# A change to a kernel

A Trainium2 kernel in raw Bass. Each change is traced through the code before it is run; then its result is given, and at the end why.

## The inputs

From the reference program:

~~~python
D_MODEL = 1024
BATCH = 1
SEQ = 256
DEPTH = 1
POOL_WINDOWS = (2, 4, 8, 16)
POOL_GROUPS = len(POOL_WINDOWS)
POOL_GROUP_DIM = D_MODEL // 8
POOL_WIDTH = POOL_GROUPS * POOL_GROUP_DIM
DN_HEAD_DIM = 128
DN_HEADS = D_MODEL // 128
DN_WIDTH = DN_HEADS * DN_HEAD_DIM
CONV_WIDTH = 4
CHUNK = 64
FFN_HIDDEN = ((8 * D_MODEL // 3) + 127) // 128 * 128
N_SUBLAYERS = 3
RMS_EPS = 1e-6
L2_EPS = 1e-6
MIX_IN_SIZES = (POOL_WIDTH, DN_WIDTH, DN_WIDTH, DN_WIDTH, DN_WIDTH, DN_HEADS, DN_HEADS, D_MODEL, D_MODEL)
MIX_IN_WIDTH = int(sum(MIX_IN_SIZES))
MIX_IN_SPLITS = tuple(int(s) for s in np.cumsum(MIX_IN_SIZES)[:-1])
DEPTH_2 = 2
N_ATTN_HEADS = 8
ATTN_HEAD_DIM = 64
ATTN_WIDTH = N_ATTN_HEADS * ATTN_HEAD_DIM
MOBA_BLOCK = 256
MOBA_TOPK = 3
Q_CHUNK = 16
CONV_WIDTH_2 = 512
CONV_K = 3
N_BRANCH = 2
SPLIT_SIZES = (ATTN_WIDTH, ATTN_WIDTH, ATTN_WIDTH, CONV_WIDTH_2, CONV_WIDTH_2, CONV_WIDTH_2, D_MODEL, D_MODEL)
IN_COLS = sum(SPLIT_SIZES)
PEER_HEADS = 8
def setup_inputs(seed=0):
    out = dict(first_inputs(seed))
    for name, value in second_inputs(seed + 1).items():
        if name != "x":
            out[name + "_2"] = value
    return out
def setup_inputs(seed=0):
    import zlib
    import numpy as np
    out = dict(_drawn_inputs(seed))
    spreads = {}
    factors = {'ada_b': 2.9, 'dn_norm_g': 3.818, 'norm2_g_2': 2.827, 'final_g_2': 2.902}
    for name, (base, spread) in spreads.items():
        noise = np.random.default_rng([zlib.crc32(name.encode()), seed]).standard_normal(out[name].shape)
        drawn = base * np.exp(spread * noise) if base else spread * noise
        out[name] = __import__('jax').numpy.asarray(drawn.astype(out[name].dtype))
    for name, factor in factors.items():
        out[name] = (out[name] * factor).astype(out[name].dtype)
    return out
~~~

## The kernel

This version passes the check below. Parts that the changes do not touch are left out, as marked.

~~~python
from contextlib import ExitStack
import numpy as np
import concourse.bass as bass
from concourse import mybir
ALU = mybir.AluOpType
ACT = mybir.ActivationFunctionType
F32 = mybir.dt.float32
F32R = mybir.dt.float32r
BF16 = mybir.dt.bfloat16
U32 = mybir.dt.uint32
AX = mybir.AxisListType.X
P = 128
T = 256
TT = T // P
D = 1024
DT = D // P
# ... lines 17 to 19 left out
NPOOL = len(POOL_WINDOWS)
PADP = 16
# ... lines 22 to 26 left out
LAYERS = 2
# ... lines 28 to 35 left out
UNIT = 1024
# ... lines 37 to 47 left out
U_L2 = U_FFN2 + N_FFN
O_QK, O_V, O_REST, O_AP, O_CP, O_OUT, O_WQ, O_SK, O_PEER = 0, 8, 12, 40, 44, 48, 56, 72, 74
N_L2 = O_PEER + 2 * NKEYS
N_UNITS = U_L2 + LAYERS * N_L2
# ... lines 52 to 58 stand in the diff
def _layout():
    at = 0
    for name, n in (("c", 8), ("c2", 8), ("ada_b", N_ADA1), ("b_ada2", LAYERS * N_ADA2), ("norm_g", 24),
                    ("final_g", 8), ("conv_w", CONV * 24), ("pool_scale", 4), ("dn_g", 1), ("a_log", 8),
# ... lines 63 to 66 left out
N_PAR = _layout()
# ... lines 68 to 77 left out
def _layout2():
    at = 0
    for name, n in (("upto", 128), ("future", 128), ("levels", LEVELS * 128), ("inv_count", NPOOL * T),
# ... lines 81 to 84 left out
N_K2 = _layout2()
N_SMALLW = 8 * 16 + NPOOL * 128
ARENA = T * NKEYS
K2_AT = ARENA - N_K2 - N_SMALLW
EXTRA = 3328
def build(nc, weights, ada_weights, params, const1, const2, smallw, out):
    with ExitStack() as ctx:
        def sb(name, shape, dt=F32):
            return ctx.enter_context(nc.sbuf_tensor(name, shape, dt))
        sems = {}
        def sem(name):
            if name not in sems:
                sems[name] = ctx.enter_context(nc.semaphore(name))
            return sems[name]
        ring = sb("ring", [P, RING, UNIT])
        x_t = sb("x_t", [P, DT, T])
        w_hi = sb("w_hi", [P, 2, UNIT], F32R)
        w_lo = sb("w_lo", [P, 2, UNIT], F32R)
        h_hi = sb("h_hi", [P, DT, T], F32R)
        h_lo = sb("h_lo", [P, DT, T], F32R)
        act_hi = sb("act_hi", [P, 2, T], F32R)
        act_lo = sb("act_lo", [P, 2, T], F32R)
        arena = sb("arena", [P, ARENA])
        extra = sb("extra", [P, EXTRA])
        par = sb("par", [P, N_PAR])
        k1 = sb("k1", [P, N_K1])
        mod = sb("mod", [P, N_ADA1 + LAYERS * N_ADA2])
        nscale = sb("nscale", [P, 7 * 8])
# ... lines 113 to 115 left out
        acc = ctx.enter_context(nc.psum_tensor("acc", [P, 4, 512], F32))
        st = ctx.enter_context(nc.psum_tensor("st", [P, 4, 512], F32))
        acc_t = acc[:, :, :].rearrange("p b (u t) -> p (b u) t", u=2)
        def pc(name, i=0, n=None):
            at, size = _COLS[name]
            return par[:, at + i:at + i + (size - i if n is None else n)]
# ... lines 122 to 136 left out
        upto, future = k2c("upto"), k2c("future")
# ... lines 138 to 140 left out
        sw_at = K2_AT + N_K2
# ... lines 142 to 146 left out
        ada_ring = ar(ARENA // 2, ADA_RING, UNIT)
# ... lines 148 to 150 left out
        nh = ar(23816, DT, T)
# ... lines 152 to 209 left out
        experts = arena[:, :].rearrange("p (n t) -> p n t", t=T)
        half1 = ARENA // 2
        qq = ar(0, 16, T)
# ... lines 213 to 232 left out
        ada_landed = [sem(f"ada_landed{s}") for s in range(ADA_RING)]
        ada_taken = sem("ada_taken")
        ada_piece = sem("ada_piece")
        ada_diag = sem("ada_diag")
# ... lines 237 to 239 left out
        def landed_count(u, i=None, per=0):
            assert per % RING == 0
            n = 16 * (u // RING + 1)
            return n if i is None else i * (16 * (per // RING)) + n
        def plus(i, per, n):
            return n if i is None else i * per + n
        stage_done = sem("stage_done")
        def stage(eng, n):
            eng.drain().then_inc(stage_done, 1)
            eng.wait_ge(stage_done, 4 * n)
# ... lines 250 to 257 left out
        ST = {}
# ... lines 259 to 264 left out
        def quarter(banks, r):
            return banks[:, r // 2, (r % 2) * T:(r % 2) * T + T]
        def shift1(s):
            return mod[:, 24 * s:24 * s + 8]
        def scale1(s):
            return mod[:, 24 * s + 8:24 * s + 16]
        def gate1(s):
            return mod[:, 24 * s + 16:24 * s + 24]
        def mod2(l, k):
            at = N_ADA1 + N_ADA2 * l + 8 * k
            return mod[:, at:at + 8]
# ... lines 276 to 281 stand in the diff
                for s in range(RING):
                    sp.wait_ge(taken, i * RING + (s + 1 - RING))
                    sp.dma_start(ring[:, s, :],
                                 weights[bass.ds(i * RING + s, 1), :, :].rearrange("a p n -> p (a n)"))\
                      .then_inc(landed[s], 16)
        @block.scalar
        def _(eng):
# ... lines 289 to 296 stand in the diff
                    eng.wait_ge(used, plus(i, per, nth(u - 2)))
                nc_a.activation(w_hi[:, u % 2, :], ring[:, u % RING, :], ACT.Copy).then_inc(hi_ready, 1)
            def step(u, i=None, per=0):
                if u + 2 < N_UNITS:
                    hi(u + 2, i, per)
                else:
                    eng.wait_ge(used, nth(u))
            def steps(u, n):
                for k in range(n):
                    step(u + k)
            def split(name, before, src, n):
                for half in range(2):
                    t = slice(half * n // 2, (half + 1) * n // 2)
                    eng.wait_ge(sem(name + "_full"), before + half + 1)
                    nc_a.activation(h_hi[:, t, :], src[:, t, :], ACT.Copy).then_inc(sem(name + "_hi"), 1)
            def norm(n, m=None):
                eng.wait_ge(sem("sumsq"), n + 1)
                nc_a.activation(std, st[:, 3, 0:T], ACT.Sqrt, scale=1.0 / D, bias=kc("eps")).then_inc(sem("std"), 1)
                if m is not None:
                    split("norm", 2 * m, nh, DT)
            eng.wait_ge(sem("par_in"), 16)
            eng.wait_ge(sem("k1_in"), 16)
            nc_a.activation(sc[:, :], pc("c"), ACT.Silu).then_inc(sem("silu_c"), 1)
            hi(U_FFN1)
# ... lines 321 to 326 stand in the diff
                    nc_a.activation(gate_s[:, b, :], st[:, b, 0:T], ACT.Silu).then_inc(sem("silu_gate"), 1)
                def upper(j, i=None):
                    eng.wait_ge(sem("act"), plus(i, 4, FT * f + j + 1))
                    nc_a.activation(act_hi[:, j % 2, :], act[:, j % 2, :], ACT.Copy).then_inc(sem("act_hi"), 1)
                def body(j, i=None, per=0):
                    silu((j + 1) % 2)
                    step(base + 3 + 3 * j, i, per)
                    upper(j + 1, i)
                    step(base + 4 + 3 * j, i, per)
                    step(base + 5 + 3 * j, i, per)
                step(base)
                silu(0)
                step(base + 1)
                upper(0)
                step(base + 2)
# ... lines 342 to 347 left out
            norm(1, 1)
            for p in range(14):
                steps(U_MIX + 2 * p, 2)
                src = st[:, p % 4, :].rearrange("p (u t) -> p u t", u=2)
                if p < 2:
                    dst = xp[:, 2 * p:2 * p + 2, PADP:PADP + T]
                else:
                    dst = qkv_raw[:, 2 * (p - 2):2 * (p - 1), 3:3 + T]
                nc_a.activation(dst, src, ACT.Copy).then_inc(sem("proj_out"), 1)
# ... lines 357 to 361 left out
            for p in range(14, 26):
                steps(U_MIX + 2 * p, 2)
# ... lines 364 to 369 left out
                dst = (z_s, g_pool, g_dn)[m // 4][:, 2 * (m % 4):2 * (m % 4) + 2, :]
                src = st[:, p % 4, :].rearrange("p (u t) -> p u t", u=2)
                nc_a.activation(dst, src, ACT.Silu if m < 4 else ACT.Sigmoid).then_inc(sem("proj_out"), 1)
            eng.wait_ge(sem("ba_psum"), 1)
            ba_ps = acc[:, 0, 0:32].rearrange("p (c n) -> p c n", n=16)
# ... lines 375 to 385 left out
            steps(U_POOLP, 4)
# ... lines 387 to 399 left out
            for q in range(6):
                eng.wait_ge(sem("tok_t"), q + 1)
                for j in range(4):
                    n = 4 * q + j
                    src = acc[:, q % 4, j * 128:(j + 1) * 128]
# ... lines 405 to 416 left out
            def out_of(dst, src, name):
                nc_a.activation(dst, src.rearrange("p (a b) -> p a b", b=128), ACT.Copy).then_inc(sem(name), 1)
# ... lines 419 to 421 left out
            for g in range(2):
                eng.wait_ge(sem("s1_psum"), g + 1)
                out_of(s1[:, 4 * g:4 * g + 4, :], acc[:, 2 + g, :], "s1")
            for g in range(2):
                eng.wait_ge(sem("vn1_psum"), g + 1)
                out_of(v_new[:, 8 + 4 * g:12 + 4 * g, :], acc[:, g, :], "vn1")
# ... lines 428 to 437 left out
            steps(U_DNP, 8)
            split("merged", 0, merged, 8)
            steps(U_MIXO, 8)
# ... lines 441 to 443 left out
            norm(3)
            stage(eng, ST["final1"])
            for l in range(LAYERS):
                U = U_L2 + N_L2 * l
                norm(4 + 2 * l, 3 + 2 * l)
                for p in range(20):
                    steps(U + O_QK + 2 * p, 2)
                    src = st[:, p % 4, :].rearrange("p (u t) -> p u t", u=2)
                    if p < 4:
                        dst = qk2[:, 2 * p:2 * p + 2, :]
                    elif p < 6:
                        dst = vt[:, 2 * p - 8:2 * p - 6, :]
                    elif p < 12:
                        dst = bch[:, 2 * p - 12:2 * p - 10, :]
                    else:
                        dst = (ga2, gc2)[(p - 12) // 4][:, 2 * ((p - 12) % 4):2 * ((p - 12) % 4) + 2, :]
                    nc_a.activation(dst, src, ACT.Copy if p < 12 else ACT.Sigmoid).then_inc(sem("proj2"), 1)
                stage(eng, ST[f"proj{l}"])
                eng.wait_ge(sem("v_tok"), l + 1)
                nc_a.activation(v2, acc[:, 0:2, :], ACT.Copy).then_inc(sem("v2"), 1)
                for h in range(AH):
# ... lines 465 to 472 left out
                    nc_a.activation(pt_b[b], acc[:, b, 0:384], ACT.Copy).then_inc(sem("pt"), 1)
                for m in range(2):
                    eng.wait_ge(sem("pv"), 8 * l + 4 * m + 4)
                    nc_a.activation(h_hi[:, 2 * m:2 * m + 2, :], acc[:, 2 + m, :].rearrange("p (u t) -> p u t", u=2),
# ... lines 477 to 480 left out
                steps(U + O_AP, 8)
                split("mrg2", 2 * l, mrg2, 8)
                steps(U + O_OUT, 8)
                stage(eng, ST[f"out{l}"])
                norm(5 + 2 * l, 4 + 2 * l)
                for p in range(8):
                    steps(U + O_WQ + 2 * p, 2)
                    nc_a.activation(qq[:, 2 * p:2 * p + 2, :], st[:, p % 4, :].rearrange("p (u t) -> p u t", u=2),
                                    ACT.Copy).then_inc(sem("qq"), 1)
                for u in range(2):
                    for t in range(TT):
                        for half in range(2):
                            if (t, half) == (1, 1):
                                step(U + O_SK + u)
                            else:
                                eng.wait_ge(sem("sk"), 6 * l + 3 * u + 2 * t + half + 1)
                            nc_a.activation(scores[:, 16 * t + 8 * u + 4 * half:16 * t + 8 * u + 4 * half + 4, :],
                                            acc[:, 2 * t + half, :].rearrange("p (a b) -> p a b", b=128), ACT.Copy)\
                                .then_inc(sem("scores"), 1)
                stage(eng, ST[f"wq{l}"])
                base = U + O_PEER
                n_key = NKEYS * l
                def gelu_of(n, i=None):
                    dst = experts[:, n, :] if i is None else \
                        experts[:, bass.ds(i * 4 + n, 1), :].rearrange("p a t -> p (a t)")
                    nc_a.activation(dst, st[:, n % 2, 0:T], ACT.Gelu_apprx_tanh).then_inc(sem("gelu"), 1)
                def u_half(first):
                    step(base + first)
                    with eng.Fori(0, HALF // 4 - 1) as i:
                        for k in range(4):
                            gelu_of(first + k, i)
                            step(base + first + k + 1, i, 4)
                    for n in range(first + HALF - 4, first + HALF):
                        gelu_of(n)
                        if n + 1 < first + HALF:
                            step(base + n + 1)
# ... lines 517 to 525 left out
                def upper(n, i=None):
                    src = experts[:, n, :] if i is None else \
                        experts[:, bass.ds(i * 4 + n, 1), :].rearrange("p a t -> p (a t)")
                    nc_a.activation(act_hi[:, n % 2, :], src, ACT.Copy).then_inc(sem("gated_hi"), 1)
                def v_half(first):
                    v_base = base + NKEYS
                    upper(first)
                    upper(first + 1)
                    with eng.Fori(0, HALF // 4 - 1) as i:
                        for k in range(4):
                            eng.wait_ge(used, plus(i, 4, nth(v_base + first + k)))
                            upper(first + k + 2, i)
                            step(v_base + first + k, i, 4)
                    for n in range(first + HALF - 4, first + HALF):
                        if n + 2 < first + HALF:
                            eng.wait_ge(used, nth(v_base + n))
                            upper(n + 2)
                        step(v_base + n)
# ... lines 544 to 547 left out
            norm(8)
        @block.vector
        def _(eng):
# ... lines 551 to 553 left out
            def lo(u, i=None, per=0):
                eng.wait_ge(hi_ready, plus(i, per, nth(u)))
                v.tensor_tensor(w_lo[:, u % 2, :], ring[:, u % RING, :], w_hi[:, u % 2, :], ALU.subtract)\
                    .then_inc(taken, 1)
            def step(u, i=None, per=0):
                if u + 2 < N_UNITS:
                    lo(u + 2, i, per)
                else:
                    eng.wait_ge(used, nth(u))
            def steps(u, n):
                for k in range(n):
                    step(u + k)
            def split(name, before, src, n, at=0):
                for half in range(2):
                    t = slice(half * n // 2, (half + 1) * n // 2)
                    eng.wait_ge(sem(name + "_hi"), before + half + 1)
                    v.tensor_tensor(h_lo[:, t, :], src[:, t, :], h_hi[:, t, :], ALU.subtract)\
                        .then_inc(sem(name + "_lo"), 1)
            def norm(n, a, b, dst, m=None):
                v.tensor_tensor(nh, x_t[:, :, :], x_t[:, :, :], ALU.mult).then_inc(sem("sq"), 1)
                eng.wait_ge(sem("std"), n + 1)
                link(v.reciprocal(rstd, std))
                for t in range(DT):
                    ins = v.scalar_tensor_tensor(out=dst[:, t, :], in0=x_t[:, t, :], scalar=a[:, t:t + 1], in1=rstd,
                                                 op0=ALU.mult, op1=ALU.mult)
                if b is None:
                    ins.then_inc(sem("normed"), 1)
                    return
                link(ins)
                for t in range(DT):
                    ins = v.tensor_scalar(dst[:, t, :], dst[:, t, :], b[:, t:t + 1], None, ALU.add)
                    if t % 4 == 3:
                        ins.then_inc(sem("norm_full"), 1)
                split("norm", 2 * m, nh, DT)
            def mac(q, k, sums, i=None):
                n = 8 * q + k
                vec = sc if q < N_ADA1 // 8 else pc("c2")
                w = ada_ring[:, n % ADA_RING, :]
                eng.wait_ge(ada_landed[n % ADA_RING], plus(i, 16 * (8 // ADA_RING), 16 * (n // ADA_RING + 1)))
                if k == 0:
                    ins = v.tensor_scalar(sums, w, vec[:, k:k + 1], None, ALU.mult)
                else:
                    eng.wait_ge(ada_taken, plus(i, 8, n))
# ... lines 597 to 616 stand in the diff
                                            in1=pc("norm_g", 8 * s, 8), op0=ALU.add, op1=ALU.mult))
            def scale2_of(l, k):
                at = 24 + 16 * l + 8 * k
                link(v.scalar_tensor_tensor(out=nscale[:, at:at + 8], in0=mod2(l, 3 * k + 1), scalar=1.0,
                                            in1=pc(("n1g2", "n2g2")[k], 8 * l, 8), op0=ALU.add, op1=ALU.mult))
            eng.wait_ge(sem("par_in"), 16)
            eng.wait_ge(sem("silu_c"), 1)
            eng.wait_ge(sem("k1_in"), 16)
            for q in range(Q_FFN[0]):
                for k in range(8):
                    mac(q, k, part[:, q % 2, :])
                    if k == 3 and q > 0:
                        take_block(q - 1, st[:, 2 * ((q - 1) % 2):, :])
            lo(U_FFN1)
            lo(U_FFN1 + 1)
            take_block(Q_FFN[0] - 1, st[:, 2 * ((Q_FFN[0] - 1) % 2):, :])
            add_bias(0, Q_FFN[0])
            scale1_of(0)
            eng.wait_ge(sem("x_in"), 16)
            stage(eng, ST["ada"])
            def add_to_x(gate):
                for t in range(DT):
                    ins = v.scalar_tensor_tensor(out=x_t[:, t, :], in0=acc_t[:, t, :], scalar=gate[:, t:t + 1],
                                                 in1=x_t[:, t, :], op0=ALU.mult, op1=ALU.add)
                link(ins)
            def ffn(f):
                norm((0, 2)[f], nscale[:, 16 * f:16 * f + 8], shift1(2 * f), nh, (0, 2)[f])
                base = (U_FFN1, U_FFN2)[f]
                def mult(j, i=None):
                    eng.wait_ge(sem("silu_gate"), plus(i, 4, FT * f + j + 1))
                    b = j % 2
                    v.tensor_tensor(act[:, b, :], gate_s[:, b, :], st[:, 2 + b, 0:T], ALU.mult).then_inc(sem("act"), 1)
                def lower(j, i=None):
                    eng.wait_ge(sem("act_hi"), plus(i, 4, FT * f + j + 1))
                    b = j % 2
                    v.tensor_tensor(act_lo[:, b, :], act[:, b, :], act_hi[:, b, :], ALU.subtract)\
                        .then_inc(sem("act_lo"), 1)
                q0 = Q_FFN[f]
                def body(j, i=None, per=0):
                    t, k = max(j - 1, 0) // 4, (j - 1) % 4
                    sums = part_ffn[:, t, :] if i is None else \
                        part_ffn[:, bass.ds(i * 1 + t, 1), :].rearrange("p a n -> p (a n)")
                    step(base + 2 + 3 * j, i, per)
                    if j > 0:
# ... lines 661 to 672 stand in the diff
                lower(0)
                for j in range(5):
                    body(j)
                with eng.Fori(0, (FT - 6) // 4) as i:
                    for j in range(4):
                        body(5 + j, i, 12)
                take_block(q0 + 4, st[:, 2:4, :])
                add_bias(q0, q0 + 5)
                link(v.tensor_scalar(half_gate[:, 8 * f:8 * f + 8], gate1(2 * f), 0.5, None, ALU.mult))
                step(base + N_FFN - 1)
# ... lines 683 to 687 left out
            norm(1, nscale[:, 8:16], shift1(1), nh, 1)
# ... lines 689 to 703 left out
            for p in range(26):
                steps(U_MIX + 2 * p, 2)
# ... lines 706 to 708 left out
            ba_ps = acc[:, 0, 0:32].rearrange("p (c n) -> p c n", n=16)
# ... lines 710 to 724 left out
            steps(U_POOLP, 4)
# ... lines 726 to 732 left out
            for m in range(8):
                eng.wait_ge(sem("rn_b"), m + 1)
                v.tensor_tensor(qkv[:, 2 * m:2 * m + 2, :], qkv[:, 2 * m:2 * m + 2, :],
                                acc[:, m % 4, :].rearrange("p (u t) -> p u t", u=2), ALU.mult)\
# ... lines 737 to 787 left out
            for m in range(4):
                eng.wait_ge(sem("rno_b"), m + 1)
                o2 = o_t[:, 2 * m:2 * m + 2, :]
                link(v.scalar_tensor_tensor(out=o2, in0=o2, scalar=pc("dn_g"),
                                            in1=acc[:, m, :].rearrange("p (u t) -> p u t", u=2),
# ... lines 793 to 798 left out
            steps(U_DNP, 8)
# ... lines 800 to 805 left out
            steps(U_MIXO, 8)
# ... lines 807 to 810 left out
            norm(3, pc("final_g"), None, x_t)
            scale2_of(0, 0)
            stage(eng, ST["final1"])
            for l in range(LAYERS):
                U = U_L2 + N_L2 * l
                norm(4 + 2 * l, nscale[:, 24 + 16 * l:32 + 16 * l], mod2(l, 0), nh, 3 + 2 * l)
                for k in range(40):
                    step(U + O_QK + k)
                    if l == 0:
                        mac(Q_PROJ + k // 8, k % 8, part[:, (Q_PROJ + k // 8) % 2, :])
                        if k % 8 == 2 and k > 8:
                            q = Q_PROJ + k // 8 - 1
                            take_block(q, acc[:, 2 * (q % 2):, :])
# ... lines 824 to 851 left out
                for m in range(2):
                    eng.wait_ge(sem("y_hi"), 2 * l + m + 1)
                    v.tensor_tensor(h_lo[:, 2 * m:2 * m + 2, :], acc[:, 2 + m, :].rearrange("p (u t) -> p u t", u=2),
                                    h_hi[:, 2 * m:2 * m + 2, :], ALU.subtract)
# ... lines 856 to 870 stand in the diff
                v.tensor_tensor(gc2, acc_t, gc2, ALU.mult).then_inc(sem("acc_free"), 1)
                eng.wait_ge(sem("acc_free"), 2 * l + 2)
                for half in range(2):
                    t = slice(4 * half, 4 * half + 4)
                    v.tensor_tensor(mrg2[:, t, :], mrg2[:, t, :], gc2[:, t, :], ALU.add).then_inc(sem("mrg2_full"), 1)
                split("mrg2", 2 * l, mrg2, 8)
# ... lines 877 to 891 stand in the diff
                def pace(n):
                    paced["work"] += n
                    while paced["units"] < HALF and paced["work"] >= PACE * (paced["units"] + 1):
                        step(base + paced["units"])
                        paced["units"] += 1
                def top16(src, vals, places, n, width):
                    for half in range(2):
                        at = slice(8 * half, 8 * half + 8)
                        for k in range(n):
                            ins = v.max(vals[:, k, at], src[:, k, :])
                            pace(width)
                        link(ins)
                        for k in range(n):
                            ins = v.max_index(places[:, k, at], vals[:, k, at], src[:, k, :])
                            pace(width)
                        link(ins)
                        if half == 0:
                            for k in range(n):
                                ins = v.match_replace(src[:, k, :], vals[:, k, at], src[:, k, :], -3.4028234e38)
# ... lines 911 to 958 left out
                def build(half, g, i=None):
                    n = 2 * TURNS * l + TURNS * half + g
                    if g > 0:
                        eng.wait_ge(sem("g_psum"), plus(i, 2, n))
                    at = slice(GROUP * g, GROUP * g + GROUP) if i is None else                         bass.ds(i * (2 * GROUP) + GROUP * g, GROUP)
                    for k, dst, numbers in ((1, hot_r, kc("iota")[:, HALF * half:HALF * half + HALF]),
                                            (0, hot_l, kc("iota"))):
                        width = NKEYS if k == 0 else HALF
                        v.tensor_tensor(dst, selt[:, k, at].unsqueeze(2).to_broadcast([P, GROUP, width]),
                                        numbers.unsqueeze(1).to_broadcast([P, GROUP, width]), ALU.is_equal)                            .then_inc(sem("hot_l" if k == 0 else "hot_eq"), 1)
                def multiply(half, g, i=None):
                    n = 2 * TURNS * l + TURNS * half + g
                    eng.wait_ge(sem("g_psum"), plus(i, 2, n + 1))
                    at = slice(GROUP * g, GROUP * g + GROUP) if i is None else                         bass.ds(i * (2 * GROUP) + GROUP * g, GROUP)
# ... lines 973 to 975 left out
                def lower(n, i=None):
                    eng.wait_ge(sem("gated_hi"), plus(i, 4, NKEYS * l + n + 1))
                    src = experts[:, n, :] if i is None else                         experts[:, bass.ds(i * 4 + n, 1), :].rearrange("p a t -> p (a t)")
                    v.tensor_tensor(act_lo[:, n % 2, :], src, act_hi[:, n % 2, :], ALU.subtract)                        .then_inc(sem("gated_lo"), 1)
# ... lines 980 to 986 left out
                def u_turn(half, g, i=None):
                    u = base + HALF + 2 * g
                    step(u, i, 4)
                    build(half, g, i)
                    step(u + 1, i, 4)
                    if g > 0:
                        multiply(half, g - 1, i)
                def v_turn(half, g, i=None):
                    u = base + NKEYS + 2 * g
                    if g < TURNS - 1:
                        lower(2 * g + 2, i)
                    step(u, i, 4)
                    build(half, g, i)
                    if g < TURNS - 1:
                        lower(2 * g + 3, i)
                    step(u + 1, i, 4)
# ... lines 1003 to 1007 left out
                lower(0)
                lower(1)
# ... lines 1010 to 1012 left out
                lower(HALF)
                lower(HALF + 1)
                with eng.Fori(0, HALF // 4 - 1) as i:
                    for k in range(4):
                        lower(HALF + k + 2, i)
                        step(v_base + HALF + k, i, 4)
                for n in range(NKEYS - 4, NKEYS):
                    if n + 2 < NKEYS:
                        lower(n + 2)
                    step(v_base + n)
                add_to_x(mod2(l, 5))
                stage(eng, ST[f"peer_d{l}"])
            norm(8, pc("final_g2"), None, nh)
        @block.gpsimd
# ... lines 1027 to 1050 stand in the diff
            for buf in (xp, pool_a, pool_b):
                ins = g.memset(buf[:, :, 0:PADP], 0.0)
            link(ins)
            eng.wait_ge(sem("proj_out"), 2)
            src = xp
            for k in range(NPOOL):
                dst = (pool_a, pool_b)[k % 2]
                w = 1 << k
                link(g.tensor_tensor(dst[:, k:NPOOL, PADP:PADP + T], src[:, k:NPOOL, PADP:PADP + T],
                                     src[:, k:NPOOL, PADP - w:PADP + T - w], ALU.add))
                src = dst
            eng.wait_ge(sem("k2_in"), 16)
# ... lines 1063 to 1073 left out
                    eng.wait_ge(sem("lv_x"), 4 * (lv - 1))
                g.tensor_tensor(off_t[lv % 2], a_t, level_mask[:, lv, :].unsqueeze(1).to_broadcast([P, 16, P]),
                                ALU.mult).then_inc(sem("lv_off"), 1)
            for name in ("mix_solve", "mix_state", "mix_o", "mix_out"):
# ... lines 1078 to 1094 stand in the diff
                    t, s = r // 2, r % 2
                    eng.wait_ge(sem("place"), 4 * l + r + 1)
                    hv = hot[:, s, :].rearrange("p (g k a) -> p g k a", k=TOPK, a=TOPK)
                    g.tensor_tensor(hv, hv, tif5[:, 8 * t:8 * t + 8, s, :].unsqueeze(2)
                                    .to_broadcast([P, 8, TOPK, TOPK]), ALU.mult).then_inc(sem("place_key"), 1)
                stage(eng, ST[f"peer_a{l}"])
                def weigh(half, n, i=None):
                    eng.wait_ge(sem("hot_eq"), plus(i, 1, 2 * TURNS * l + TURNS * half + n + 1))
                    at = slice(GROUP * n, GROUP * n + GROUP) if i is None else bass.ds(i * GROUP + GROUP * n, GROUP)
# ... lines 1104 to 1111 left out
            eng.dma_start(out, nh.rearrange("p a t -> p (a t)")).then_inc(sem("out"), 16)
            eng.wait_ge(sem("out"), 16)
        @block.tensor
        def _(eng):
            mm = nc.tensor.matmul
            def product(u, dst, hi_t, lo_t, i=None, per=0, first=False, last=False, shared=False):
                eng.wait_ge(hi_ready, plus(i, per, nth(u)))
                for t in range(DT):
                    w = w_hi[:, u % 2, t * P:(t + 1) * P]
                    start = first and (t == 0 if shared else t % 2 == 0)
                    mm(dst(t), w, hi_t(t), start=start, stop=False, skip_group_check=True)
                    mm(dst(t), w, lo_t(t), start=False, stop=False, skip_group_check=True)
                eng.wait_ge(taken, plus(i, per, u + 1))
                for t in range(DT):
                    ins = mm(dst(t), w_lo[:, u % 2, t * P:(t + 1) * P], hi_t(t), start=False,
                             stop=last and (t == DT - 1 or not shared), skip_group_check=True)
                ins.then_inc(used, 1)
            def norm(m=None):
                n = norm_count[0]
                norm_count[0] += 1
                eng.wait_ge(sem("sq"), n + 1)
                for t in range(DT):
                    ins = mm(st[:, 3, 0:T], ones, nh[:, t, :], start=t == 0, stop=t == DT - 1)
                ins.then_inc(sem("sumsq"), 1)
                if m is not None:
                    eng.wait_ge(sem("norm_lo"), 2 * m + 2)
            norm_count = [0]
            def piece(q, r, dst, sums, i=None):
                eng.wait_ge(ada_taken, plus(i, 8, 8 * q + 8))
                mm(dst, ones, sums, start=True, stop=True, skip_group_check=True).then_inc(ada_piece, 1)
            def total(q, banks, reused=True):
                if reused:
                    eng.wait_ge(ada_diag, 4 * (q - 1))
                for r in range(4):
                    piece(q, r, quarter(banks, r), part[:, q % 2, r * T:(r + 1) * T])
            eng.wait_ge(sem("k1_in"), 16)
            for q in range(Q_FFN[0]):
                total(q, st[:, 2 * (q % 2):, :], reused=q >= 2)
            eng.wait_ge(sem("zrow"), 1)
            stage(eng, ST["ada"])
            def clear_acc():
                for b in range(4):
                    mm(acc[:, b, :], zrow[0:1, :], zrow[0:1, :].unsqueeze(1).to_broadcast([1, 4, P]), start=True, stop=False,
                       skip_group_check=True)
            def accumulate(u, b, i=None, per=0, last=False):
                product(u, lambda t: acc_t[:, t, :], lambda t: act_hi[:, b, :], lambda t: act_lo[:, b, :],
                        i, per, last=last)
            def tile(dst, u, i=None, per=0):
                product(u, lambda t: dst, lambda t: h_hi[:, t, :], lambda t: h_lo[:, t, :], i, per,
                        first=True, last=True, shared=True)
            def ffn(f):
# ... lines 1163 to 1168 left out
                q0 = Q_FFN[f]
                def body(j, i=None, per=0):
                    if j > 4:
                        t, r = (j - 1) // 4 - 1, (j - 1) % 4
                        sums = part_ffn[:, t, r * T:(r + 1) * T] if i is None else \
# ... lines 1174 to 1176 left out
                    eng.wait_ge(sem("act_lo"), plus(i, 4, FT * f + j + 1))
# ... lines 1178 to 1190 left out
            def pairs(base, n, sem_name, before, behind=None):
                for p in range(n):
                    if p >= 4:
                        eng.wait_ge(sem(sem_name), before + p - 3)
                    for k in range(2):
                        tile(st[:, p % 4, k * T:(k + 1) * T], base + 2 * p + k)
                        if behind is not None:
                            behind(2 * p + k)
            norm(1)
            pairs(U_MIX, 26, "proj_out", 0)
            eng.wait_ge(sem("sw_in"), 16)
# ... lines 1202 to 1207 left out
            def kmajor(base, n, at=0, waits=None, behind=None):
                for k in range(n):
                    if waits is not None:
# ... lines 1211 to 1223 left out
            eng.wait_ge(sem("k2_in"), 16)
# ... lines 1225 to 1254 left out
            for q in range(6):
                if q >= 4:
                    eng.wait_ge(sem("tok_out"), q - 3)
                for j in range(4):
                    n = 4 * q + j
                    src = qkv[:, 16 + n % 8, (n // 8) * P:(n // 8 + 1) * P] if n < 16 else qkv[:, 8 + n - 16, 0:P]
# ... lines 1261 to 1316 left out
            for m in range(4):
                for k in range(2):
                    ins = mm(acc[:, m, k * T:(k + 1) * T], select[0:8, 2 * m + k, :], rn[0:8, :],
# ... lines 1320 to 1327 left out
            norm()
            stage(eng, ST["final1"])
            for l in range(LAYERS):
                U = U_L2 + N_L2 * l
                norm(3 + 2 * l)
                def behind_proj(k):
                    if l == 0 and k % 8 == 1 and k > 8:
                        q = Q_PROJ + k // 8 - 1
                        total(q, acc[:, 2 * (q % 2):, :])
                pairs(U + O_QK, 20, "proj2", 20 * l, behind_proj)
# ... lines 1338 to 1346 left out
                def values_of(h):
# ... lines 1348 to 1351 left out
                    nc.tensor.transpose(acc[:, b, 0:128], p_b[b][:, 0, 0:128], ident)
                    nc.tensor.transpose(acc[:, b, 128:256], p_b[b][:, 1, 0:128], ident)
                    nc.tensor.transpose(acc[:, b, 256:384], p_b[b][:, 1, 128:256], ident)\
# ... lines 1355 to 1357 left out
                    o = acc[64 * b:64 * b + 64, 2 + m // 2, (m % 2) * T:(m % 2) * T + T]
# ... lines 1359 to 1362 left out
                for t in range(TT):
                    for n in range(4):
                        ins = nc.tensor.transpose(acc[:, t, n * P:(n + 1) * P], vt[:, n, t * P:(t + 1) * P], ident)
                ins.then_inc(sem("v_tok"), 1)
                scores_of(0)
                eng.wait_ge(sem("v2"), l + 1)
                for h in range(AH):
                    if h + 1 < AH:
# ... lines 1371 to 1391 stand in the diff
                    eng.wait_ge(taken, n_u + 1)
                    for t in range(TT):
                        for half in range(2):
                            if u == 1:
                                eng.wait_ge(sem("scores"), 8 * l + 2 * t + half + 1)
                            for k in range(4):
                                n = 4 * half + k
                                for part_ in (w_hi, w_lo):
                                    w = part_[:, n_u % 2, n * P:(n + 1) * P].bitcast(F32)
                                    ins = mm(acc[:, 2 * t + half, k * P:(k + 1) * P],
# ... lines 1402 to 1407 stand in the diff
                def u_tile(n, i=None):
                    if n_key + n >= 2:
                        eng.wait_ge(sem("gelu"), plus(i, 4, n_key + n - 1))
                    tile(st[:, n % 2, 0:T], base + n, i, 4)
# ... lines 1412 to 1424 left out
                def token_gates(half, g, i=None):
                    n = 2 * TURNS * l + TURNS * half + g
                    eng.wait_ge(sem("hot_l"), plus(i, 2, n + 1))
                    eng.wait_ge(sem("hot_r"), plus(i, 2, n + 1))
                    if n >= 2:
                        eng.wait_ge(sem("g_mult"), plus(i, 2, n - 1))
# ... lines 1431 to 1446 left out
                def v_unit(n, i=None):
                    eng.wait_ge(sem("gated_lo"), plus(i, 4, n_key + n + 1))
                    accumulate(base + NKEYS + n, n % 2, i, 4, last=n == NKEYS - 1)
# ... lines 1450 to 1460 left out
            norm()
# ... lines 1462 to 1494 left out
def _weights(a):
# ... lines 1496 to 1498 left out
    for base, w_in, w_out in ((U_FFN1, "ffn1_w_in", "ffn1_w_out"), (U_FFN2, "ffn2_w_in", "ffn2_w_out")):
# ... lines 1500 to 1516 left out
    for l in range(LAYERS):
        U = U_L2 + l * N_L2
# ... lines 1519 to 1530 left out
        base = U + O_PEER
# ... lines 1532 to 1534 left out
def kernel(**inputs):
# ... lines 1536 to 1538 left out
    weights, smallw = _weights(a)
# ... lines 1540 to 1547 left out
    params = np.concatenate([cols[n] for n in _COLS] + [x], 1)
# ... lines 1549 to 1558 left out
~~~

## The check

Each version is built for the chip and then run in the instruction-level simulator with its race detector on. The run must end, and the outputs must be finite and agree with the reference within bounds. A version can fail by a data race, a semaphore race, a deadlock, NaN or inf, wrong values, a read of memory that it has not written, or a refusal by the build. The simulator fills memory that was never written with NaN and refuses most reads of bytes that still belong to an earlier tile.

## Change 1, to the kernel above

~~~diff
--- before.py
+++ after.py
@@ -52,7 +52,7 @@
 ADA_RING = 4
 N_BLOCKS = (N_ADA1 + LAYERS * N_ADA2) // 8
 Q_FFN = (3, 8)
-OUT_TAKES = {1: 17, 7: 18, 12: 19}
+OUT_TAKES = {1: 17, 12: 18, 23: 19}
 Q_PROJ, Q_OUT = 13, 18
 assert N_UNITS % RING == 0
 _COLS = {}
@@ -276,6 +276,10 @@
         block = ctx.enter_context(nc.Block())
         @block.sync
         def _(sp):
+            sp.dma_start(par[:, :], params[:, 0:N_PAR]).then_inc(sem("par_in"), 16)
+            sp.wait_ge(ada_landed[1], 16)
+            sp.dma_start(x_t[:, :, :].rearrange("p a t -> p (a t)"), params[:, N_PAR:N_PAR + DT * T])\
+              .then_inc(sem("x_in"), 16)
             for s in range(RING):
                 sp.dma_start(ring[:, s, :], weights[s]).then_inc(landed[s], 16)
             with sp.Fori(1, N_UNITS // RING) as i:
@@ -289,8 +293,6 @@
             link = linker(eng, "act_chain")
             nc_a = nc.scalar
             eng.dma_start(k1[:, :], const1).then_inc(sem("k1_in"), 16)
-            eng.dma_start(arena[:, K2_AT:K2_AT + N_K2], const2).then_inc(sem("k2_in"), 16)
-            eng.dma_start(arena[:, sw_at:sw_at + N_SMALLW], smallw).then_inc(sem("sw_in"), 16)
             def hi(u, i=None, per=0):
                 eng.wait_ge(landed[u % RING], landed_count(u, i, per))
                 if u >= U_FFN1 + 2:
@@ -321,6 +323,9 @@
             hi(U_FFN1 + 1)
             stage(eng, ST["ada"])
             def ffn(f):
+                if f == 0:
+                    eng.dma_start(arena[:, K2_AT:K2_AT + N_K2], const2).then_inc(sem("k2_in"), 16)
+                    eng.dma_start(arena[:, sw_at:sw_at + N_SMALLW], smallw).then_inc(sem("sw_in"), 16)
                 norm((0, 2)[f], (0, 2)[f])
                 base = (U_FFN1, U_FFN2)[f]
                 def silu(b):
@@ -597,20 +602,24 @@
                     ins = v.scalar_tensor_tensor(out=sums, in0=w, scalar=vec[:, k:k + 1], in1=sums,
                                                  op0=ALU.mult, op1=ALU.add)
                 ins.then_inc(ada_taken, 1)
-            def take(q, r, src, i=None, upto=None):
+            def take(q, r, src, i=None, upto=None, between=None):
+                n = 4 * q + r
                 eng.wait_ge(ada_piece, plus(i, 4, 4 * q + (r if upto is None else upto) + 1))
+                if n > 0:
+                    eng.wait_ge(sem("ada_mod"), plus(i, 4, n))
                 v.tensor_tensor(diag, src.rearrange("p (u n) -> p u n", n=P),
                                 ident.unsqueeze(1).to_broadcast([P, 2, P]), ALU.mult).then_inc(ada_diag, 1)
-                eng.wait_ge(ada_diag, plus(i, 4, 4 * q + r + 1))
-                dst = mod[:, 8 * q + 2 * r:8 * q + 2 * r + 2] if i is None else \
-                    mod[:, bass.ds(i * 8 + (8 * q + 2 * r), 2)]
+                if between is not None:
+                    between()
+                eng.wait_ge(ada_diag, plus(i, 4, n + 1))
+                dst = mod[:, 2 * n:2 * n + 2] if i is None else mod[:, bass.ds(i * 8 + 2 * n, 2)]
                 v.tensor_reduce(dst, diag, AX, ALU.add).then_inc(sem("ada_mod"), 1)
-                eng.wait_ge(sem("ada_mod"), plus(i, 4, 4 * q + r + 1))
             def take_block(q, banks):
                 for r in range(4):
                     take(q, r, quarter(banks, r), upto=r | 1)
             def add_bias(first, last):
                 cols = slice(8 * first, 8 * last)
+                eng.wait_ge(sem("ada_mod"), 4 * last)
                 link(v.tensor_tensor(mod[:, cols], mod[:, cols], pc("ada_b", 8 * first, 8 * (last - first)), ALU.add))
             def scale1_of(s):
                 link(v.scalar_tensor_tensor(out=nscale[:, 8 * s:8 * s + 8], in0=scale1(s), scalar=1.0,
@@ -661,12 +670,15 @@
                         mac(q0 + t, 2 * k, sums, i)
                     step(base + 3 + 3 * j, i, per)
                     mult(j + 1, i)
-                    lower(j + 1, i)
-                    if j > 4:
-                        take(q0 + t - 1, k, st[:, 2 + (j + 1) % 2, T:2 * T], i)
-                    step(base + 4 + 3 * j, i, per)
                     if j > 0:
                         mac(q0 + t, 2 * k + 1, sums, i)
+                    lower(j + 1, i)
+                    def last_step():
+                        step(base + 4 + 3 * j, i, per)
+                    if j > 4:
+                        take(q0 + t - 1, k, st[:, 2 + (j + 1) % 2, T:2 * T], i, between=last_step)
+                    else:
+                        last_step()
                 step(base)
                 step(base + 1)
                 mult(0)
@@ -856,15 +868,15 @@
                 eng.wait_ge(sem("yc_hi"), l + 1)
                 v.tensor_tensor(h_lo[:, 4:8, :], yc, h_hi[:, 4:8, :], ALU.subtract)
                 stage(eng, ST[f"attn{l}"])
-                def out_steps(first, n):
+                def out_steps(first, n, banks=st):
                     for k in range(first, first + n):
                         step(U + O_AP + k)
                         if l == 0:
-                            for m in range(3 * k // 2, 3 * (k + 1) // 2):
+                            for m in range(3 * k // 4, 3 * (k + 1) // 4):
                                 mac(Q_OUT + m // 8, m % 8, part[:, (Q_OUT + m // 8) % 2, :])
                             if k in OUT_TAKES:
                                 q = OUT_TAKES[k]
-                                take_block(q, st[:, 2 * (q % 2):, :])
+                                take_block(q, banks[:, 2 * (q % 2):, :])
                 out_steps(0, 4)
                 v.tensor_tensor(mrg2, acc_t, ga2, ALU.mult).then_inc(sem("acc_free"), 1)
                 out_steps(4, 4)
@@ -877,15 +889,18 @@
                 out_steps(8, 8)
                 add_to_x(mod2(l, 2))
                 if l == 0:
+                    add_bias(Q_PROJ, Q_OUT)
+                    scale2_of(0, 1)
+                stage(eng, ST[f"out{l}"])
+                norm(5 + 2 * l, nscale[:, 32 + 16 * l:40 + 16 * l], mod2(l, 3), nh, 4 + 2 * l)
+                out_steps(16, 16, acc)
+                steps(U + O_SK, 2)
+                if l == 0:
                     q = N_BLOCKS - 1
                     take_block(q, st[:, 2 * (q % 2):, :])
-                    add_bias(Q_PROJ, N_BLOCKS)
-                    scale2_of(0, 1)
+                    add_bias(Q_OUT, N_BLOCKS)
                     scale2_of(1, 0)
                     scale2_of(1, 1)
-                stage(eng, ST[f"out{l}"])
-                norm(5 + 2 * l, nscale[:, 32 + 16 * l:40 + 16 * l], mod2(l, 3), nh, 4 + 2 * l)
-                steps(U + O_WQ, 18)
                 stage(eng, ST[f"wq{l}"])
                 base = U + O_PEER
                 paced = {"work": 0, "units": 0}
@@ -1027,24 +1042,20 @@
         def _(eng):
             link = linker(eng, "pool_chain")
             g = nc.gpsimd
-            eng.dma_start(par[:, :], params[:, 0:N_PAR]).then_inc(sem("par_in"), 16)
-            eng.dma_start(x_t[:, :, :].rearrange("p a t -> p (a t)"), params[:, N_PAR:N_PAR + DT * T])\
-               .then_inc(sem("x_in"), 16)
             def ada_loads(first, last):
-                def load(n, i=None):
-                    if i is not None:
-                        eng.wait_ge(ada_taken, i * ADA_RING + (n - ADA_RING + 1))
-                    src = ada_weights[n] if i is None else \
-                        ada_weights[bass.ds(i * ADA_RING + n, 1), :, :].rearrange("a p n -> p (a n)")
+                def load(n, i):
+                    eng.wait_ge(ada_taken, i * ADA_RING + (n - ADA_RING + 1))
+                    src = ada_weights[bass.ds(i * ADA_RING + n, 1), :, :].rearrange("a p n -> p (a n)")
                     eng.dma_start(ada_ring[:, n % ADA_RING, :], src).then_inc(ada_landed[n % ADA_RING], 16)
-                if first == 0:
-                    for n in range(ADA_RING):
-                        load(n)
-                    first = ADA_RING
                 with eng.Fori(0, (last - first) // ADA_RING) as i:
                     for k in range(ADA_RING):
                         load(first + k, i)
-            ada_loads(0, 8 * Q_FFN[0])
+            def first_loads(first):
+                for n in range(first, first + ADA_RING):
+                    eng.dma_start(ada_ring[:, n % ADA_RING, :], ada_weights[n])\
+                       .then_inc(ada_landed[n % ADA_RING], 16)
+            first_loads(0)
+            ada_loads(ADA_RING, 8 * Q_FFN[0])
             stage(eng, ST["ada"])
             ada_loads(8 * Q_FFN[0], 8 * Q_FFN[1])
             stage(eng, ST["ffn0"])
@@ -1078,17 +1089,22 @@
                 stage(eng, ST[name])
             ada_loads(8 * Q_FFN[1], 8 * Q_PROJ)
             stage(eng, ST["ffn1"])
+            first_loads(8 * Q_PROJ)
             stage(eng, ST["final1"])
             for l in range(LAYERS):
                 if l == 0:
-                    ada_loads(8 * Q_PROJ, 8 * Q_OUT)
+                    ada_loads(8 * Q_PROJ + ADA_RING, 8 * Q_OUT)
                 stage(eng, ST[f"proj{l}"])
                 link(g.memset(zc[:, :, 0:2], 0.0))
                 g.tensor_tensor(zc[:, :, 2:2 + T], bch[:, 4:8, :], bch[:, 8:12, :], ALU.mult).then_inc(sem("zc"), 1)
+                if l == 0:
+                    first_loads(8 * Q_OUT)
                 stage(eng, ST[f"attn{l}"])
                 if l == 0:
-                    ada_loads(8 * Q_OUT, 8 * N_BLOCKS)
+                    ada_loads(8 * Q_OUT + ADA_RING, 8 * Q_OUT + 3 * 16 // 4)
                 stage(eng, ST[f"out{l}"])
+                if l == 0:
+                    ada_loads(8 * Q_OUT + 3 * 16 // 4, 8 * N_BLOCKS)
                 stage(eng, ST[f"wq{l}"])
                 tif5 = tif.rearrange("p (g s) k -> p g s k", s=2)
                 for r in range(4):
@@ -1371,21 +1387,18 @@
                         scores_of(h + 1)
                     values_of(h)
                 stage(eng, ST[f"attn{l}"])
-                def behind_out(k):
+                def behind_out(k, banks=st):
                     if l == 0 and k + 1 in OUT_TAKES:
                         q = OUT_TAKES[k + 1]
-                        total(q, st[:, 2 * (q % 2):, :])
+                        total(q, banks[:, 2 * (q % 2):, :])
                 kmajor(U + O_AP, 4, behind=behind_out)
                 eng.wait_ge(sem("acc_free"), 2 * l + 1)
                 kmajor(U + O_CP, 4, at=4, behind=lambda k: behind_out(4 + k))
                 kmajor(U + O_OUT, 8, waits=lambda k: (sem("mrg2_lo"), 2 * l + k // 4 + 1),
                        behind=lambda k: behind_out(8 + k))
-                if l == 0:
-                    q = N_BLOCKS - 1
-                    total(q, st[:, 2 * (q % 2):, :])
                 stage(eng, ST[f"out{l}"])
                 norm(4 + 2 * l)
-                pairs(U + O_WQ, 8, "qq", 8 * l)
+                pairs(U + O_WQ, 8, "qq", 8 * l, lambda k: behind_out(16 + k, acc))
                 eng.wait_ge(sem("qq"), 8 * l + 8)
                 for u in range(2):
                     n_u = U + O_SK + u
@@ -1402,6 +1415,9 @@
                                              qq[:, 8 * u + n, t * P:(t + 1) * P], w,
                                              start=part_ is w_hi, stop=part_ is w_lo)
                             ins.then_inc(used if (t, half) == (1, 1) else sem("sk"), 1)
+                if l == 0:
+                    q = N_BLOCKS - 1
+                    total(q, st[:, 2 * (q % 2):, :])
                 stage(eng, ST[f"wq{l}"])
                 base = U + O_PEER
                 n_key = NKEYS * l
~~~

### Trace

1. The diff in order.
- `OUT_TAKES` becomes {1:17, 12:18, 23:19}.
- Sync now loads `par`, waits `ada_landed[1]` for 16, then loads `x_t`; the Pool loads are removed.
- Scalar issues the `const2` and `smallw` loads after stage `ada`.
- `take` waits `ada_mod` at its start instead of its end and accepts `between`; `add_bias` waits `ada_mod`.
- The FFN body runs the odd `mac` earlier and puts a step inside `take`.
- `out_steps` spreads 24 macs over 32 units, the last 16 during WQ, with block 19 in `acc`.
- Block 20 and its bias move behind SK.
- Pool gets `first_loads` before stages `final1` and `attn0`, and splits the output-phase loads.
- TensorE gets matching `total` calls.

2. Can the Sync wait hang? `first_loads(0)` issues loads 0 to 3 with no wait, so load 1 brings `ada_landed[1]` to 16. Load 5 needs `ada_taken >= 2`, reached only after mac 1 saw 16. The value 16 is thus one complete DMA. Scalar and Vector wait `par_in`; Vector waits `x_in` before stage `ada`. The ring loads queue behind, with no cycle.

3. Are the constants read early? The printed consumers wait: Pool and TensorE wait `k2_in` in the mixer, TensorE waits `sw_in`. The two DMAs write the same addresses as before, which had to be kept clear from the start in the passing code. Vector's and Scalar's own waits, if they have any, are in left-out lines, and a reader that nothing orders behind the DMA would already have been unordered against it.

4. `take`, with n = 4q+r. The write of `diag` follows `ada_mod >= n`, so reduction n-1 is finished. The reduction follows `ada_diag >= n+1`. First FFN: q0=3, j=5 gives t=1, k=0, n=12; the initial three blocks supplied exactly 12. Middle trip i=1, j=7 gives n=14+4=18. Last trip i=3, j=8 gives n=15+12=27. `take_block(7)` then covers 28 to 31, and `add_bias(3, 8)` waits 32. For f=1 the start is n=32 and the bias waits 52. Each wait has its increments.

5. Does the `between` step release PSUM too early? The step raises `taken` after the diagonal multiply, which is the only PSUM read in `take`; the reduction reads SBUF. Vector is a strict FIFO per the Trainium skill's Tensor engine page, and the multiply is still issued before the step. The protection of the st quarter remains. The same-engine SBUF dependencies have explicit waits.

6. Does the earlier odd mac create a cycle? It waits its landing and, for k>0, `ada_taken >= n`. Pool's load n needs only `ada_taken >= n-3`. Neither depends on the later lower or step. At j=20 macs 2k and 2k+1 are 6 and 7 of the fifth block; all 40 are supplied.

7. Output macs are range(3k//4, 3(k+1)//4). k=0 gives none; k=1 gives m=0; k=10 gives m=7; k=15 gives m=11; k=21 gives m=15; k=22 gives m=16; k=31 gives m=23. Pool's ranges are loads 144-147 first, 148-155 in two trips, then 156-167 in three trips. Before stage `out0` exactly macs 144-155 run; afterwards loads 156 onward need 153 and up, already met at the first trip. No landing is missing.

8. TensorE matching. Block 17: `behind_out(0)`, Vector takes at k=1. Block 18: `behind_out(11)` waits `ada_taken >= 152`, met by the mac at k=10. Vector's step 10 needs only unit 10 used, so there is no loop. Block 19: x=6 in WQ waits 160, met at k=21, whose step needs unit 21; TensorE has passed unit 22. Block 20 waits 168, met at k=31. The `ada_diag` waits are 64, 68, 72 and 76, behind the takes of 15, 16, 17 and 18.

9. `part` reuse: block 18 starts at k=1 over block 16, taken in projection; block 19 starts at k=11 over 17, taken at k=1; block 20 starts at k=22 over 18, taken at k=12. Each take waits TensorE's pieces, closing the overwrite hazard.

10. PSUM: block 18 uses st 0-1 while `kmajor` fills `acc`. Block 19 uses acc 2-3 after `add_to_x` and stage `out0`; WQ uses st. SK writes acc only after `taken` for unit SK, raised at k=30, behind the take at k=23. Block 20 uses st 0-1 after `qq >= 8`, while Scalar copies acc. No bank is shared.

11. Modulation use. Blocks 13-17 get bias before `scale2_of(0,1)`, which reads block 13. The next norm reads blocks 12 and 13; `mod2(0,5)` is block 14. Layer 1 reads blocks 15-20, of which 18-20 are biased behind SK before stage `wq0`. `add_bias(13,18)` waits 72, reached with block 17; the last waits 84.

12. Early loads. `first_loads(104)` follows stage `ffn1`, so all macs through 103 are done, and norm 3 uses `nh` at 23816, outside the ring at 16384-20479. `first_loads(144)` follows stage `proj0`, after mac 143. Whether attention temporaries share the ring's columns cannot be tested: their definitions are left out.

13. Does SK overwrite anything now kept alive? `qq` is columns 0-4095, clear of the ring. `scores` needs 4096 columns, more than `extra` holds. Its address is left out. Paced u tiles fill the lower half of `experts` during `top16`, which points to `scores` in the upper half, where the ring also lies. Scalar may copy u=0 scores once TenserE has `taken` for SK, raised at k=30, while macs 22 and 23 still read ring slots 2 and 3. Thus an overlap would be a race; columns 20480-32767 also offer room. The addresses of `part` and `diag` are hidden as well. This remains open rather than found. (The engine named here is TensorE.)

14. Layer 1: no macs run, but `out_steps(16,16,acc)` performs the 16 WQ steps and `steps(U + O_SK, 2)` the remaining two, equal to the former 18. Operand kinds are unchanged.

15. All counts, banks and waits that are printed close. The riskiest new access is block 19 in `acc`, closed by stage `out0` on one side and the `taken` wait before SK on the other. The residual danger is an arena overlap during attention or SK, which would show as a data race. The forecast is a pass, with substantial doubt for that layout.

Verdict before the run: it passes the check (chance of passing: 60 in 100).

### Result

The version failed with a data race.

~~~text
PsumBankConflict: PSUM bank conflict (core 0): PE WRITE(st) and the earlier DVE READ(st) both use PSUM bank 7, partitions 0-31, and nothing orders them: the earlier instruction is DVE instruction #252 and engine PE is only synchronized with DVE instructions through #251.
Prior Instruction I-2671 : DVE TensorTensor wait:S[ada_mod]>=R[DVE_tmp_2626] out=[dt.float32@arena_set+22528:[[32768, 128], [1, 256]]] in=[dt.float32@st_set+1792:[[2048, 128], [1, 256]], dt.float32@k1_set:[[946, 128], [0, 2], [1, 128]]] op=AluOpType.mult  update:S[ada_diag]++1
Current Instruction I-7613 :  PE Matmult wait:S[ada_taken]>=64 out=[dt.float32@st_set+1536:[[2048, 128], [1, 256]]] in=[dt.float32@arena_set+5632:[[32768, 128], [1, 256]], dt.float32@k1_set+128:[[946, 128], [1, 128]]] start_tensor_calc=True stop_tensor_calc=True tile_size=(128, 128) tile_position=(0, 0)  update:S[ada_piece]++1
~~~

## Trying a fix

The message pairs Vector's diagonal multiply, which reads `st_set+1792`, with a TensorE matmul that writes `st_set+1536`; both lie in bank 3 of `st`, PSUM bank 7. The matmul waits `ada_taken` for 64 = 8*7 + 8, so it is piece r = 2 of block 7, likely called behind the FFN loop in left-out lines. The read is `take` 27, at j = 20, in bank 2 + 21 % 2 = 3. Before the change Vector ran take 27, the step and then the odd `mac`, whose increment to 64 covered the read. The moved `mac(q0 + t, 2 * k + 1, sums, i)` raises 64 before the multiply. The step inside `take` raises `taken` only for the unit behind this FFN. TensorE must wait `ada_diag` for 28 = 4*7, and for 48 in the second FFN, block 12. A wait in `piece` supplies both and keeps the new Vector order.

~~~diff
--- before.py
+++ after.py
@@ -1155,4 +1155,6 @@
             def piece(q, r, dst, sums, i=None):
                 eng.wait_ge(ada_taken, plus(i, 8, 8 * q + 8))
+                if i is None and r == 0 and q - 4 in Q_FFN:
+                    eng.wait_ge(ada_diag, 4 * q)
                 mm(dst, ones, sums, start=True, stop=True, skip_group_check=True).then_inc(ada_piece, 1)
             def total(q, banks, reused=True):
~~~

Multiply 27 raises `ada_diag` to 28, so pieces 28 to 31 follow the read; block 12 is covered alike with 48. No cycle arises: that multiply needs only piece 27, and the old 64 wait demanded even more of Vector. Increment 29 follows `ada_piece` 30, hence the wait. Only q = 7 and 12 match the condition. The doubt is the hidden call's order of r, and the unprinted arena layout during attention and SK, where a second race may show. Chance of passing: 66 in 100.

The patched version failed with a data race.

~~~text
RaceCondition: Single-core race (core 0)
WRITE(arena) without proper synchronization with prior op READ(arena) which is DVE instruction #1175, but this WRITE is only synchronized with DVE instructions through #1174.
Prior Instruction I-4333 : DVE TensorScalarPtr wait:S[ada_taken]>=166 out=[dt.float32@arena_set+20480:[[32768, 128], [1, 1024]]] in=[dt.float32@arena_set+18432:[[32768, 128], [1, 1024]], dt.float32@par_set+14:[[397, 128], [1, 1]], dt.float32@arena_set+20480:[[32768, 128], [1, 1024]]] op0=AluOpType.mult reverse0=False op1=AluOpType.add reverse1=False apply_transpose=False is_tensor_scalar_addr=False is_scalar_tensor_tensor=True is_tensor_tensor_scan=False negate_second_output=False  update:S[ada_taken]++1
[cut]
~~~

### A second try, on top of the first

The first fault is gone; the run now shows another that it hid. The read is `mac` 166 on `arena_set+18432` = 16384 + 2 * 1024, ring slot 2, as DVE #1175. The writer is cut from the message, but likely it is Scalar's copy into `scores`, the overlap that step 13 left open: at `half1` its columns for t = 1, u = 0 start at 16384 + 16 * 128 = 18432. In `out_steps(16, 16, acc)`, k = 30 raises `taken` for the first SK unit, likely DVE #1174, and only then runs mac 166; k = 31 adds mac 167. TensorE may start SK on that `taken`, and Scalar follows through `sk`. The line `out_steps(16, 16, acc)` sets it off. A repair must hold the first copy until `ada_taken` is 8 * 21 = 168; waiting on Scalar covers both macs and leaves TensorE free.

~~~diff
--- before.py
+++ after.py
@@ -493,4 +493,6 @@
                     nc_a.activation(qq[:, 2 * p:2 * p + 2, :], st[:, p % 4, :].rearrange("p (u t) -> p u t", u=2),
                                     ACT.Copy).then_inc(sem("qq"), 1)
+                if l == 0:
+                    eng.wait_ge(ada_taken, 8 * N_BLOCKS)
                 for u in range(2):
                     for t in range(TT):
~~~

Count 168 is the last `ada_taken` value and comes after every landing and ring read, so all four slots are free for `scores`. Mac 167 needs units whose high parts Scalar issued in its WQ steps before this wait, and no SK score, so no cycle forms. The accumulators at 20480 and the diagonal at 22528 lie past 4096 columns from 16384. The hidden address of `scores` and any overlap behind this point remain the risk. Chance of passing: 80 in 100.

The patched version passed the check.

The run confirms that both waits together pass; the patched version was not run on a chip. They cure both races and keep the change. "leaves TensorE free" is not quite true: for u = 1 TensorE waits on `scores`, so it too is held behind mac 167. The first two copies wait longer than the likely layout asks. The address of `scores` and the call with q = 7 rest on left-out lines. The writer of the second race is cut from the message, so Scalar's copy is inferred from the slot and from the wait that made the run pass.

## Why change 1 failed

The rule that decides the first case is in the Trainium skill's PSUM page: two engines in one bank × quadrant collide even on different columns, and the hardware does not arbitrate. A chip could raise `PSUM_COLLISION` and read wrong data whenever the two overlap; how often that happens was not measured.

The rule for the second fault is that an increment vouches for nothing that its engine issues after it. The `taken` that admits the SK products says nothing of macs issued after it, and the arena columns they read may be written only once something that shows those macs done, here their own count, has been waited for. Before the change no output mac ran beside WQ or SK: all stood in front of stage `out0`, which kept the copies behind every ring read.

The trace in hindsight. Step 5 went wrong. It closed on "The protection of the st quarter remains", assuming that some TensorE wait consumes the `taken` raised by the step in `take`. It ran no last trip, where that step is base+64 and its `lo` serves base+66, a unit of no FFN product.

Step 6 examined the moved mac only for a cycle and named both macs of j = 20, but did not ask who waits for the count 64. The printed `eng.wait_ge(ada_taken, plus(i, 8, 8 * q + 8))` in `piece`, with `take_block(q0 + 4, st[:, 2:4, :])` giving the banks, would have shown it. Step 10 checked banks only for blocks 18 to 20, so step 15's "All counts, banks and waits that are printed close" was false.

Step 13 raised the second fault as a real question and left it open. The second run shows a race on ring slot 2, and the patched version passes once Scalar waits for the last mac. Whether the copies overlap the ring depends on the hidden address of `scores`, so the printed code could not settle it. What it did show is that no printed wait orders macs 166 and 167 before the copies.

To carry over. When an increment is moved ahead of an access on its engine, list every wait by another engine on that semaphore and ask whether it was also what ordered the access; in PSUM, ask it for the whole bank × quadrant. Check the loop's last trip, where the next unit's count may have no waiter before the memory is reused. When work moves into a later phase, ask what shows that its last access is done before that phase reuses the memory.
